# A change to a kernel

A Trainium2 kernel in raw Bass. Each change is traced through the code before it is run; then its result is given, and at the end why.

## The inputs

From the reference program:

~~~python
D_MODEL = 1024
BATCH = 1
SEQ = 256
DEPTH = 2
GRID_W = 64
CTX_LEN = 256
N_MIXERS = 4
D_FF = -(-8 * D_MODEL // (3 * 256)) * 256
DEEPNORM_ALPHA = (2 * DEPTH) ** 0.25
DEEPNORM_BETA = (8 * DEPTH) ** -0.25
LN_EPS = 1e-5
RMS_EPS = 1e-6
ROPE_BASE = 10000.0
CHUNK = 64
NEG_INF = -1e30
RET_HEADS = 4
RET_DK = D_MODEL // RET_HEADS
RET_DV = 2 * RET_DK
NA_HEADS = 16
NA_DH = D_MODEL // NA_HEADS
NA_WIN_ROWS = 8
NA_WIN_COLS = 16
NA_QBLOCK_W = 16
NA_BAND_W = NA_QBLOCK_W + NA_WIN_COLS
MLA_HEADS = 16
MLA_NOPE = 64
MLA_ROPE = 32
MLA_V = 64
MLA_Q_LORA = 512
MLA_KV_LORA = 256
MLA_QBLOCK = 128
HG_EXPAND = 128
HG_HEADS = D_MODEL // HG_EXPAND
HG_DI = D_MODEL // HG_HEADS
HG_FDIM = HG_HEADS * HG_EXPAND
DN_HEADS = 8
DN_HEAD_DIM = 128
DN_WIDTH = DN_HEADS * DN_HEAD_DIM
DN_CONV = 4
DN_CHUNK = 64
DA_HEADS = 12
DA_HEAD_DIM = 64
DA_WIDTH = DA_HEADS * DA_HEAD_DIM
DA_PATTERNS = ((128, 1), (512, 4), (2048, 16))
DA_BLOCK = 128
ALIBI_MAX_EXP = 8.0
D_FF_2 = 2816
N_ADA = 9
def setup_inputs(seed=0):
    out = dict(first_inputs(seed))
    for name, value in second_inputs(seed + 1).items():
        if name != "x":
            out[name + "_2"] = value
    return out
def setup_inputs(seed=0):
    import zlib
    import numpy as np
    out = dict(_drawn_inputs(seed))
    spreads = {}
    factors = {'ada_b': 5.332,
     'ln_g': 2.697,
     'na_rpb': 8.0,
     'ln_ffn1_2': 8.0,
     'ln_mix_2': 8.0,
     'ln_ffn2_2': 8.0,
     'a_log_2': 2.702,
     'dn_norm_2': 8.0,
     'final_norm_2': 2.832}
    for name, (base, spread) in spreads.items():
        noise = np.random.default_rng([zlib.crc32(name.encode()), seed]).standard_normal(out[name].shape)
        drawn = base * np.exp(spread * noise) if base else spread * noise
        out[name] = __import__('jax').numpy.asarray(drawn.astype(out[name].dtype))
    for name, factor in factors.items():
        out[name] = (out[name] * factor).astype(out[name].dtype)
    return out
~~~

## The kernel

This version passes the check below. Parts that the changes do not touch are left out, as marked.

~~~python
from contextlib import ExitStack, contextmanager
import numpy as np
import concourse.bass as bass
from concourse import mybir
F32 = mybir.dt.float32
F32R = mybir.dt.float32r
ALU = mybir.AluOpType
ACT = mybir.ActivationFunctionType
AX = mybir.AxisListType
P = 128
T = 256
D = 1024
KD = D // P
FF = 2816
KF = FF // P
ALPHA = float(4 ** 0.25)
# ... lines 17 to 22 stand in the diff
DN_H = 8
DA_H, DA_DH = 12, 64
DA_W = DA_H * DA_DH
NLEV = 7
TRI = 3 * P
IN_Z, IN_BA = 3 * D, 4 * D
IN_DA = IN_BA + 2 * DN_H
IN_GATE = IN_DA + 3 * DA_W
def shape_tables():
    p = np.arange(P)
    t = np.arange(T)
    ident = np.eye(P)
    ones = np.ones((P, P))
# ... lines 36 to 38 left out
    rows, cols = (t // GRID).astype(np.float32), (t % GRID).astype(np.float32)
# ... lines 40 to 58 left out
    for j in range(NLEV):
        b = 2 ** j
        s_, t_ = p[:, None], p[None, :]
# ... lines 62 to 65 left out
class Program:
    def __init__(self, nc, counted):
# ... lines 68 to 72 left out
        self.last = {}
# ... lines 74 to 76 left out
        for engine in ("pe", "dve", "act", "pool"):
            self.sem("done_" + engine, engine)
            self.last[engine] = ("done_" + engine,)
            self.sem("settled_" + engine)
        self.sem("settled_sp")
    def sem(self, name, owner=None):
        self.sems[name] = self.nc.alloc_semaphore(name)
        self.base[name] = 0
        self.owner[name] = owner
        return name
    def at(self, name):
        v = self.base[name]
        for label, var in self.loops:
            k = self.counted.get((label, name), 0)
            if k:
                v = var * k + v
        return (name, v)
    def now(self, engine):
        return [self.at(name) for name in self.last[engine]]
    def wait(self, engine, *values):
        for v in values:
            if v is not None and not (isinstance(v[1], int) and v[1] <= 0):
                self.eng[engine].wait_ge(self.sems[v[0]], v[1])
    def up(self, ins, name, n=1):
        ins.then_inc(self.sems[name], n)
        self.base[name] += n
        if self.owner[name]:
            self.last[self.owner[name]] = (name,)
        return self.at(name)
    def settle(self, engine):
        self.eng[engine].sem_inc(self.sems["settled_" + engine], 1)
    def do(self, engine, issue, *args, after=(), also=None, settled=False, **kw):
        self.wait(engine, *after)
        if settled:
            self.settle(engine)
        return self.up(issue(*args, **kw), also or "done_" + engine)
    def fence(self):
        now = {e: self.now(e) for e in self.last}
        for e in now:
            self.wait(e, *[v for o in now for v in now[o]])
    @contextmanager
    def loop(self, n):
        label = self.n_loops
        self.n_loops += 1
        before = dict(self.base)
        if self.loops:
            for e in self.eng:
                self.settle(e)
        for e, names in self.last.items():
            self.last[e] = tuple(dict.fromkeys(names + self.counted.get((label, "last", e), ())))
        with self.nc.Fori(0, n) as var:
            self.loops.append((label, var))
            yield var
            self.loops.pop()
        for e, names in self.last.items():
            self.counted[(label, "last", e)] = names
        for name in self.base:
            k = self.base[name] - before.get(name, 0)
            self.counted[(label, name)] = k
            self.base[name] = before.get(name, 0) + k * n
def build(nc, a, out, slopes, upto=99):
    p = Program(nc, slopes)
    V, S, G, TE, SY = nc.vector, nc.scalar, nc.gpsimd, nc.tensor, nc.sync
    fixed = ExitStack()
    def sb(stack, name, shape, dt=F32):
        return stack.enter_context(nc.sbuf_tensor(name, shape, dt))
# ... lines 143 to 145 left out
    raw = [sb(fixed, f"weights_raw{i}", [P, SLOT]) for i in range(RING)]
    w_hi = [sb(fixed, f"weights_hi{i}", [P, SLOT], F32R) for i in range(2)]
    w_lo = [sb(fixed, f"weights_lo{i}", [P, SLOT], F32R) for i in range(2)]
    h = sb(fixed, "hidden", [P, KD, T])[:, :, :]
    sq = sb(fixed, "squares", [P, KD, T])
    table0 = sb(fixed, "ident_ones", [P, 2 * P])
# ... lines 152 to 158 stand in the diff
    ret_dec = sb(fixed, "ret_decay", [P, 2 * RET_H])
    alog = sb(fixed, "a_log", [P, 2, DN_H])
    dtb = sb(fixed, "dt_bias", [P, 2, DN_H])
    banks = [nc.alloc_psum_tensor(f"bank{i}", [P, 512], F32) for i in range(8)]
    GB = [[banks[0], banks[1]], [banks[2], banks[3]]]
    AB = banks[4:8]
    arrived = [p.sem(f"weights_arrived{i}") for i in range(RING)]
    slot_read = [p.sem(f"slot_read{i}", "dve") for i in range(RING)]
# ... lines 167 to 173 stand in the diff
        p.wait("sp", p.at(slot_read[s]))
        off = 0
        for ap in parts:
            kc, c = ap.shape[1], ap.shape[2]
            tot = sum(x.shape[2] for x in parts)
            dst = raw[s][:, 0:kc * tot].rearrange("p (k c) -> p k c", k=kc)[:, :, off:off + c]
            p.up(SY.dma_start(dst, ap), arrived[s], 16)
            off += c
        return s, parts[0].shape[1] * off
    def stage(parts):
        s, n = load(parts)
        b = st["pair"]
        st["pair"] = 1 - b
        hi, lo, src = w_hi[b][:, 0:n], w_lo[b][:, 0:n], raw[s][:, 0:n]
        t = act(hi, src, ACT.Copy, after=[p.at(arrived[s]), p.at(used[b])])
# ... lines 189 to 194 stand in the diff
        w = [x[b][:, :].rearrange("p (k c) -> p k c", k=kc) if kc * (SLOT // kc) == SLOT
             else x[b][:, 0:kc * (SLOT // kc)].rearrange("p (k c) -> p k c", k=kc) for x in (w_hi, w_lo)]
        last = compute(w, GB[i], b)
        t = p.up(last, used[b])
        if not keep_set:
            st["set"] = 1 - i
# ... lines 201 to 205 left out
        TE.matmul(out_, l[0], r[0], start=first, stop=False)
        TE.matmul(out_, l[0], r[1], start=False, stop=False)
        return TE.matmul(out_, l[1], r[0], start=False, stop=last)
    def feature_major(out_, w, c0, act_, toks, kc=KD, k0=0, first=True, last=True):
        for k in range(kc):
            m = passes(out_, [x[:, k, c0:c0 + P] for x in w], [x[:, k0 + k, toks] for x in act_],
                       first and k == 0, last and k == kc - 1)
        return m
    def token_major(out_, w, c0, c1, act_, tok0, kc=KD):
        for k in range(kc):
# ... lines 216 to 229 stand in the diff
        for i in rest:
            if i + 1 < n:
                stage(parts(i + 1))
            one(i)
    def wv(ap):
        return ap.rearrange("(k p) n -> p k n", p=P)
# ... lines 236 to 243 stand in the diff
         a["ln_b"].rearrange("l j (k p) -> (l j k) p", p=P), a["final_norm_2"].rearrange("(k p) -> k p", p=P),
         a["dn_norm_2"]],
        [a["ada_b"].rearrange("l (k p) -> (l k) p", p=P)],
# ... lines 247 to 251 left out
    ]
    C_LNG, C_LNB, C_FIN, C_DNN = 24, 56, 88, 96
    vector_load(table0[:, :], a["table0"])
# ... lines 255 to 295 stand in the diff
        return p.up(m, "done_pe")
    def rsqrt(dst, src, scale, eps, after):
        t = dve(V.tensor_scalar, dst, src, scale, eps, ALU.mult, ALU.add, after=after)
        t = act(dst, dst, ACT.Sqrt, after=[t])
        return dve(V.reciprocal, dst, dst, after=[t])
    def bc(x, n):
        return x.unsqueeze(1).broadcast_to([P, n, x.shape[1]])
    def layer_norm(hx, gcol, bcol):
# ... lines 304 to 316 left out
        for k in range(KD):
            t = dve(V.tensor_scalar, hx[:, k, :], hx[:, k, :], gcol[:, k:k + 1], bcol[:, k:k + 1],
                    ALU.mult, ALU.add, after=[t2])
        return t
    def split_affine(x, scale, shift, hi, lo, tmp, after):
        th = act(hi, x, ACT.Identity, scale=scale, bias=shift, after=after, settled=True)
        t = dve(V.tensor_scalar, tmp, x, scale, shift, ALU.mult, ALU.add, after=after)
        return dve(V.tensor_tensor, lo, tmp, hi.bitcast(F32), ALU.subtract, after=[t, th])
# ... lines 325 to 331 stand in the diff
            prod = [sb(f, nm(), [P, T]) for _ in range(2)]
            def up_one(i):
                q = st["set"]
                b = st["staged"][0][1]
                w = wview(b, KD, T)
                def compute(_, bank, __):
                    for c in range(2):
                        m = feature_major(bank[0][:, c * T:(c + 1) * T], w, c * P, act_, slice(0, T))
                    return m
                def evacuate(bank, t, raised):
                    t1 = act(gate[q][:, :], bank[0][:, 0:T], ACT.Silu, after=[t])
                    t2 = dve(V.tensor_tensor, prod[q][:, :], gate[q][:, :], bank[0][:, T:2 * T], ALU.mult,
                             after=[t1], also=raised)
# ... lines 345 to 351 stand in the diff
            def parts(i, j):
                return [cols(wd[j % 2], i * 2 * P + (j // 2) * P, P)]
            def four(i, nxt):
                for j in range(4):
                    if j < 3:
                        stage(parts(i, j + 1))
                    elif nxt is not None:
                        stage(parts(nxt, 0))
                    w = wview(st["staged"][0][1], HK, P)
                    def compute(_, bank, __):
                        return feature_major(bank[0][:, (j // 2) * T:(j // 2 + 1) * T], w, 0, mid, slice(0, T),
                                             kc=HK, k0=(j % 2) * HK, first=j % 2 == 0, last=j % 2 == 1)
                    def evacuate(bank, t, raised):
                        out_one(i * 2, bank[0][:, 0:T], t, None)
                        out_one(i * 2 + 1, bank[0][:, T:2 * T], t, raised)
                    if j == 3:
                        slab(compute, evacuate)
# ... lines 369 to 417 stand in the diff
        with ExitStack() as f:
            af = [sb(f, nm(), [P, KD, T], F32R) for _ in range(2)]
            tmp = [sb(f, nm(), [P, T]) for _ in range(2)]
            for k in range(KD):
                t = split_affine(hx[:, k, :], cur[:, 4 * KD + k:4 * KD + k + 1], cur[:, 3 * KD + k:3 * KD + k + 1],
                                 af[0][:, k, :], af[1][:, k, :], tmp[k % 2][:, :], [*p.now("dve")])
            p.wait("pe", t)
            def out_one(c, psum, t, raised):
                hc = hx[:, bass.ds(c, 1), :].rearrange("p a t -> p (a t)")
                g_ = small[:, 0:1]
                t0 = dve(V.tensor_copy, g_, cur[:, bass.ds(c + 5 * KD, 1)], after=[*p.now("dve")])
# ... lines 429 to 478 stand in the diff
                    nxt = [cols(wi, hd * RET_DK + D, RET_DK)] if which == 0 else \
                          [cols(wi, hd * RET_DV + 2 * D, T)]
                    stage(nxt)
                    w = wview(st["staged"][0][1], KD, T)
# ... lines 483 to 499 left out
                for j in range(2):
# ... lines 501 to 509 left out
                    def evacuate(bank, t, raised):
                        for c in range(2):
                            dve(V.tensor_copy, v[:, 2 * c:2 * c + 2, j * T:(j + 1) * T],
                                bank[c][:, :].rearrange("p (a n) -> p a n", a=2), after=[t],
                                also=raised if c else None)
                    slab(compute, evacuate)
                lf = small[:, 16:17]
                lb = small[:, 17:18]
                t = dve(V.tensor_copy, lf, lg[:, bass.ds(hd, 1)], after=[*p.now("dve")])
# ... lines 519 to 526 stand in the diff
                tb = act(B, B, ACT.Exp, scale=lb, after=[t])
                t = dve(V.scalar_tensor_tensor, A, d2, float(T), A, ALU.is_ge, ALU.mult, after=[ta])
                t = dve(V.scalar_tensor_tensor, B, d2, float(T), B, ALU.is_le, ALU.mult, after=[tb])
                t = dve(V.tensor_tensor, self_, A, B, ALU.add, after=[t])
                ta = act(A, d2, ACT.Exp, scale=lf, after=[t])
                t = dve(V.tensor_scalar, B, d2, -2.0 * T, None, ALU.add, after=[t])
# ... lines 533 to 535 left out
                for i in range(4):
                    for c in range(2):
                        m = TE.matmul(AB[i // 2][:, (i % 2) * T:(i % 2 + 1) * T], k_[:, c, i * P:(i + 1) * P],
                                      q[:, c, 0:T], start=c == 0, stop=c == 1)
                for i in range(2):
                    for c in range(2):
                        m = TE.matmul(AB[2][:, i * T:(i + 1) * T], k_[:, c, T + i * P:T + (i + 1) * P],
# ... lines 543 to 553 stand in the diff
                        TE.matmul(AB[c][:, 0:T], v[:, i, c * P:(c + 1) * P], Pm[:, i, :], start=i == 0, stop=i == 3)
                    for i in range(2):
                        m = TE.matmul(AB[c][:, T:2 * T], v[:, 2 + i, c * P:(c + 1) * P], Pc[:, i, :],
                                      start=i == 0, stop=i == 1)
                    t = p.up(m, "done_pe")
# ... lines 559 to 564 left out
            with ExitStack() as g2:
# ... lines 566 to 568 left out
                for j in range(2):
# ... lines 570 to 575 left out
                    def evacuate(bank, t, raised):
                        for c in range(2):
# ... lines 578 to 580 left out
                            t1 = dve(V.tensor_tensor, A, A, o[:, n, :], ALU.mult, after=[t1],
                                     also=raised if c else None)
                            split(A, z[0][:, n, :], z[1][:, n, :], [t1])
                    slab(compute, evacuate)
                for j in range(4):
# ... lines 586 to 593 left out
                    def evacuate(bank, t, raised):
                        for c in range(2):
                            yc = y[:, 2 * j + c, :]
# ... lines 597 to 609 stand in the diff
            rows_out = [sb(f, nm(), [P, D]) for _ in range(2)]
            for tt in range(2):
                for q in range(2):
                    p.wait("pe", *p.now("dve"))
                    for k in range(4):
                        m = TE.transpose(AB[2 * tt + q][:, k * P:(k + 1) * P], src[:, 4 * q + k, tt * P:(tt + 1) * P], ident)
                    t = p.up(m, "done_pe")
                    t = dve(V.tensor_copy, rows_out[tt][:, q * 512:(q + 1) * 512], AB[2 * tt + q][:, :], after=[t])
                p.wait("sp", t)
                p.up(SY.dma_start(out[0, tt * P:(tt + 1) * P, :], rows_out[tt][:, :]), stored, 16)
            p.wait("sp", p.at(stored))
            p.wait("pool", p.at(bias_sem))
# ... lines 622 to 637 stand in the diff
        v = sb(f, nm(), [P, 4, P])
        U = sb(f, "na_bias", [P, 2, 6, GRID])
        pr = [sb(f, nm(), [P, 2 * T]) for _ in range(4)]
        PT = sb(f, "na_probs_t", [P, 2, 4, T])
        ob = sb(f, nm(), [P, T])
        u_sem = p.sem("na_bias_arrived")
        p.wait("pool", bias_t)
# ... lines 645 to 650 stand in the diff
                    p.up(G.dma_start(U[half * GRID:(half + 1) * GRID, e, :, :], src), u_sem, 16)
            tu = pool(G.tensor_tensor, out=U[:, :, :, :].rearrange("p e j k -> p (e j) k"),
                      in0=U[:, :, :, :].rearrange("p e j k -> p (e j) k"), in1=bc(colwin, 12), op=ALU.add,
                      after=[p.at(u_sem), tab_t])
            stage([cols(wq, hp * P, P), cols(wq, hp * P + D, P)])
# ... lines 656 to 660 left out
            def evacuate(bank, t, raised):
                t1 = act(k_[:, :], bank[1][:, :], ACT.Copy, after=[t])
                dve(V.tensor_scalar, q[:, :], bank[0][:, 0:T], (D // NA_H) ** -0.5, None, ALU.mult, after=[t, t1],
                    also=raised)
# ... lines 665 to 698 left out
            for e in range(2):
                r_ = slice(e * GRID, e * GRID + GRID)
                for s_ in range(4):
                    m = TE.matmul(AB[0][r_, 0:T], v[:, s_, r_], PT[:, e, s_, :], start=s_ == 0, stop=s_ == 3)
            t = p.up(m, "done_pe")
# ... lines 704 to 712 stand in the diff
        def residual(src, wvw, kc, hx, gate_cols, scale=None):
            def one(i):
                w = wview(st["staged"][0][1], kc, T)
                def compute(_, bank, __):
                    for c in range(2):
                        m = feature_major(bank[0][:, c * T:(c + 1) * T], w, c * P, src, slice(0, T), kc=kc)
                    return m
                def evacuate(bank, t, raised):
                    for c in range(2):
                        n = i * 2 + c
                        dve(V.scalar_tensor_tensor, hx[:, n, :], bank[0][:, c * T:(c + 1) * T],
                            gate_cols[:, n:n + 1], hx[:, n, :], ALU.mult, ALU.add, after=[t],
                            also=raised if c else None)
                slab(compute, evacuate)
# ... lines 727 to 732 left out
    dve(V.tensor_copy, h[:, :, :], hb[:, 0, :, :], after=[*p.now("dve")])
    p.fence()
    b1.close()
    if upto == 4:
        dump(h); return
# ... lines 738 to 744 stand in the diff
        off[0] += n
        return x
    da_dist, da_lnc, gt_m, le_m, incl, strict = (take(n) for n in (TRI, TRI, P, T, TRI, TRI))
    lev = [take(P) for _ in range(NLEV)]
# ... lines 749 to 764 stand in the diff
    def rms_scale(hx, dst):
        for q in range(2):
            t = act(sq[:, 4 * q:4 * q + 4, :], hx[:, 4 * q:4 * q + 4, :], ACT.Square, after=[*p.now("dve")])
# ... lines 768 to 777 left out
    def lv(ap, l, pat="l (k p) n -> l p k n"):
        return ap.rearrange(pat, p=P)[bass.ds(l, 1)].rearrange("l p k n -> p (l k) n")
    def macaron(l, j, wg, wu, wd):
        with ExitStack() as f:
            am = [sb(f, nm(), [P, KD, T], F32R) for _ in range(2)]
            tmp = [sb(f, nm(), [P, T]) for _ in range(2)]
            normed(h, j, am, tmp)
            def out_one(c, psum, t, raised):
                hc = h[:, bass.ds(c, 1), :].rearrange("p a t -> p (a t)")
                g_ = small[:, 0:1]
# ... lines 788 to 791 left out
    def mixer(l):
        with ExitStack() as f:
            u = [sb(f, nm(), [P, KD, T], F32R) for _ in range(2)]
            tmp = [sb(f, nm(), [P, T]) for _ in range(2)]
# ... lines 796 to 834 left out
            with ExitStack() as f2:
                vb = sb(f2, "dn_v_beta", [P, DN_H, 2, P])
                MT = sb(f2, "dn_m_t", [P, DN_H, TRI])
                Aqk = sb(f2, "dn_qk", [P, DN_H, TRI])
                with ExitStack() as f3:
# ... lines 840 to 900 left out
                    with ExitStack() as f4:
# ... lines 902 to 906 left out
                        with p.loop(DN_H) as hd:
# ... lines 908 to 932 left out
                            for n, mask in ((0, incl), (1, strict)):
                                dst = Aqk if n == 0 else MT
# ... lines 935 to 942 left out
                with ExitStack() as f3:
# ... lines 944 to 947 left out
                    fl = lambda x: x.rearrange("p a t -> p (a t)")
# ... lines 949 to 1028 left out
            def project(src, wvw, kc, dst):
                def one(i):
                    w = wview(st["staged"][0][1], kc, T)
                    def compute(_, bank, __):
                        for c in range(2):
                            m = feature_major(bank[0][:, c * T:(c + 1) * T], w, c * P, src, slice(0, T), kc=kc)
                        return m
                    def evacuate(bank, t, raised):
                        dve(V.tensor_copy, dst[:, 2 * i:2 * i + 2, :].rearrange("p a t -> p (a t)"), bank[0][:, :],
                            after=[t], also=raised)
                    slab(compute, evacuate)
# ... lines 1040 to 1048 left out
            with ExitStack() as f2:
# ... lines 1050 to 1053 left out
                bias = sb(f2, "da_bias", [P, 2, TRI])
# ... lines 1055 to 1058 left out
                def one(i):
                    w = wview(st["staged"][0][1], KD, T)
                    def compute(_, bank, __):
                        for tt in range(2):
                            m = token_major(bank[0][:, tt * T:(tt + 1) * T], w, 0, T, u, tt * P)
                        return m
                    def evacuate(bank, t, raised):
                        dve(V.tensor_copy, v[:, :, i * T:(i + 1) * T], bank[0][:, :].rearrange("p (a n) -> p a n", a=2),
                            after=[t], also=raised)
                    slab(compute, evacuate)
# ... lines 1069 to 1124 left out
            with ExitStack() as f2:
# ... lines 1126 to 1128 left out
                def one(i):
                    q_ = st["set"]
                    w = wview(st["staged"][0][1], KD, T)
                    def compute(_, bank, __):
                        for c in range(2):
                            m = feature_major(bank[0][:, c * T:(c + 1) * T], w, c * P, u, slice(0, T))
                        return m
                    def evacuate(bank, t, raised):
                        s_ = sg[q_]
                        t1 = act(s_[:, :], bank[0][:, :], ACT.Sigmoid, after=[t])
                        dve(V.tensor_tensor, mt_[q_][:, :], s_[:, 0:T], ya[:, i, :], ALU.mult, after=[t1], also=raised)
                        t1 = dve(V.tensor_tensor, s_[:, T:2 * T], s_[:, T:2 * T], yb[:, i, :], ALU.mult)
                        t1 = dve(V.tensor_tensor, mt_[q_][:, :], mt_[q_][:, :], s_[:, T:2 * T], ALU.add, after=[t1])
                        split(mt_[q_][:, :], mg[0][:, i, :], mg[1][:, i, :], [t1])
                    slab(compute, evacuate)
# ... lines 1144 to 1146 left out
                def two(i):
# ... lines 1148 to 1152 left out
                    def evacuate(bank, t, raised):
                        for c in range(2):
                            n = 2 * i + c
                            dve(V.scalar_tensor_tensor, h[:, n, :], bank[0][:, c * T:(c + 1) * T],
                                cur[:, 5 * KD + n:5 * KD + n + 1], h[:, n, :], ALU.mult, ALU.add, after=[t],
                                also=raised if c else None)
                    slab(compute, evacuate)
                stream(4, lambda i: [cols(wo, i * T, T)], two)
                p.fence()
# ... lines 1162 to 1175 stand in the diff
            if j != 1:
                dve(V.tensor_scalar, gt_, gt_, 0.5, None, ALU.mult, after=[t])
        p.fence()
# ... lines 1179 to 1205 left out
    for _ in range(2):
# ... lines 1207 to 1210 left out
~~~

## The check

Each version is built for the chip and then run in the instruction-level simulator with its race detector on. The run must end, and the outputs must be finite and agree with the reference within bounds. A version can fail by a data race, a semaphore race, a deadlock, NaN or inf, wrong values, a read of memory that it has not written, or a refusal by the build. The simulator fills memory that was never written with NaN and refuses most reads of bytes that still belong to an earlier tile.

## Change 1, to the kernel above

~~~diff
--- before.py
+++ after.py
@@ -17,6 +17,8 @@
 LN_EPS = 1e-5
 RMS_EPS = 1e-6
 RING = 4
+SIDE1 = 768
+SIDE2 = 1152
 SLOT = 2048
 RET_H, RET_DK, RET_DV = 4, 256, 512
 NA_H, NA_COLS, GRID = 16, 31, 64
@@ -152,7 +154,8 @@
     ident, ones = table0[:, 0:P], table0[:, P:2 * P]
     par = sb(fixed, "vectors", [P, 6, P])
     cact = sb(fixed, "silu_c", [P, 3 * KD])
-    mods = sb(fixed, "modulation", [P, 9 * KD, 2])
+    mods1 = sb(fixed, "modulation_1", [P, 2, 6 * KD, 2])
+    mods2 = sb(fixed, "modulation_2", [P, 2, 9 * KD])
     cur = sb(fixed, "modulation_now", [P, 9 * KD])
     stat = [sb(fixed, f"stat{i}", [P, 2 * T]) for i in range(3)]
     small = sb(fixed, "small", [P, 64])
@@ -167,7 +170,7 @@
     used = [p.sem(f"weights_used{i}", "pe") for i in range(2)]
     evac = [p.sem(f"evacuated{i}", "dve") for i in range(2)]
     vecs = p.sem("vectors_arrived")
-    st = {"slot": 0, "pair": 0, "set": 0, "staged": []}
+    st = {"slot": 0, "pair": 0, "set": 0, "staged": [], "side": []}
     def load(parts):
         s = st["slot"]
         st["slot"] = (s + 1) % RING
@@ -189,6 +192,8 @@
         dve(V.tensor_tensor, lo, src, hi.bitcast(F32), ALU.subtract, after=[t], also=slot_read[s])
         st["staged"].append((s, b, parts[0].shape[1]))
     def slab(compute, evacuate, keep_set=False):
+        if st["side"]:
+            st["side"].pop(0)()
         s, b, kc = st["staged"].pop(0)
         i = st["set"]
         p.wait("pe", p.at(slot_read[s]), p.at(evac[i]))
@@ -216,14 +221,17 @@
             m = passes(out_, [x[:, k, tok0:tok0 + P] for x in act_], [x[:, k, c0:c1] for x in w],
                        k == 0, k == kc - 1)
         return m
-    def stream(n, parts, one, m=RING):
+    def stream(n, parts, one, m=RING, side=None):
         turns = (n - 1) // m
         stage(parts(0))
         if turns >= 2:
             with p.loop(turns) as i:
+                finish = side(i) if side else None
                 for j in range(m):
                     stage(parts(i * m + (j + 1)))
                     one(i * m + j)
+                if finish:
+                    finish()
             rest = range(turns * m, n)
         else:
             rest = range(n)
@@ -236,8 +244,15 @@
     def cols(v, c0, n):
         return v[:, :, bass.ds(c0, n)]
     def vector_load(dst, src):
-        return p.up(G.dma_start(dst, src), vecs, 16)
-    rows = sb(fixed, "vector_rows", [P, P])
+        return p.up(SY.dma_start(dst, src), vecs, 16)
+    b1 = ExitStack()
+    hb = sb(b1, "hidden_both", [P, 2, KD, T])
+    t1tab = sb(b1, "table1", [P, 2 * T + 2 * T + GRID])
+    pad = sb(b1, "rpb_rows", [NA_H * 7, 2 * GRID])
+    side_w = [sb(b1, f"side_weights{i}", [P, SIDE2]) for i in range(2)]
+    side_acc = sb(b1, "side_sums", [P, 2 * SIDE1])
+    f0 = ExitStack()
+    rows = sb(f0, "vector_rows", [P, 6, P])
     groups = [
         [a["c"].rearrange("o (k p) -> (o k) p", p=P), a["c_ctx"].rearrange("(k p) -> k p", p=P),
          a["c_2"].rearrange("o (k p) -> (o k) p", p=P), a["ln_g"].rearrange("l j (k p) -> (l j k) p", p=P),
@@ -255,41 +270,77 @@
     vector_load(ret_dec[:, :], a["ret_decay"].rearrange("d h -> (d h)").partition_broadcast(P))
     vector_load(alog[:, :, :].rearrange("p l h -> p (l h)"), a["a_log_2"].rearrange("l h -> (l h)").partition_broadcast(P))
     vector_load(dtb[:, :, :].rearrange("p l h -> p (l h)"), a["dt_bias_2"].rearrange("l h -> (l h)").partition_broadcast(P))
+    tok = sb(f0, "tokens", [P, 2, 2, D])
+    x_in = p.sem("tokens_arrived")
     for g, srcs in enumerate(groups):
         r0 = 0
-        p.wait("pool", *p.now("pe"))
         for s_ in srcs:
-            n = s_.shape[0]
-            t = vector_load(rows[r0:r0 + n, :], s_)
-            r0 += n
-        p.wait("pe", t, *p.now("dve"))
-        t = p.do("pe", TE.transpose, AB[0][:, 0:r0], rows[0:r0, :], ident[0:r0, 0:r0])
-        dve(V.tensor_copy, par[:, g, 0:r0], AB[0][:, 0:r0], after=[t])
-    act(cact[:, :], par[:, 0, 0:3 * KD], ACT.Silu, after=[*p.now("dve")])
-    p.fence()
-    def ada(w, n_vec, c0, n_chunks, bias):
-        wk = w
-        def one(n):
-            s, _ = load([cols(wk, n * T, T)])
-            i = st["set"]
-            st["set"] = 1 - i
-            ws = raw[s][:, :].rearrange("p (k c) -> p k c", k=KD)
-            p.wait("pe", p.at(arrived[s]), p.at(evac[i]))
-            for cb in range(2):
+            vector_load(rows[r0:r0 + s_.shape[0], g, :], s_)
+            r0 += s_.shape[0]
+    for half, src in enumerate((a["x"], a["ctx"])):
+        p.up(SY.dma_start(tok[:, half, :, :], src[0].rearrange("(a p) n -> p a n", p=P)), x_in, 16)
+    p.wait("pe", p.at(vecs))
+    for g, srcs in enumerate(groups):
+        r0 = sum(s_.shape[0] for s_ in srcs)
+        t = p.do("pe", TE.transpose, AB[g % 4][:, 0:r0], rows[0:r0, g, :], ident[0:r0, 0:r0],
+                 after=[*p.now("dve")] if g >= 4 else [])
+        dve(V.tensor_copy, par[:, g, 0:r0], AB[g % 4][:, 0:r0], after=[t])
+        if g == 0:
+            act(cact[:, :], par[:, 0, 0:3 * KD], ACT.Silu, after=[*p.now("dve")])
+    for e in ("dve", "act"):
+        p.wait(e, p.at(vecs))
+    def ada_first(wk, dst, bias):
+        with ExitStack() as f:
+            row = sb(f, "modulation_rows", [2, 6 * D])
+            def one(n):
+                s, _ = load([cols(wk, n * T, T)])
+                i = st["set"]
+                st["set"] = 1 - i
+                ws = raw[s][:, :].rearrange("p (k c) -> p k c", k=KD)
+                p.wait("pe", p.at(arrived[s]), p.at(slot_read[(s - 2) % RING]))
                 for k in range(KD):
-                    rhs = cact[:, c0 + k:c0 + k + (n_vec - 1) * KD + 1:KD]
-                    m = TE.matmul(GB[i][0][:, cb * 2:cb * 2 + n_vec], ws[:, k, cb * P:(cb + 1) * P], rhs,
-                                  start=k == 0, stop=k == KD - 1)
+                    m = TE.matmul(GB[i][0][0:2, 0:T], cact[:, k:k + KD + 1:KD], ws[:, k, :], start=k == 0,
+                                  stop=k == KD - 1)
+                t = p.up(m, "done_pe")
+                dve(V.tensor_copy, row[:, bass.ds(n * T, T)], GB[i][0][0:2, 0:T], after=[t], also=slot_read[s])
+            p.wait("pe", *p.now("act"))
+            with p.loop(6 * KD // 2 // RING) as i:
+                for j in range(RING):
+                    one(i * RING + j)
+            p.wait("pe", *p.now("dve"))
+            for n in range(6 * KD):
+                m = TE.transpose(AB[0][:, 2 * n:2 * n + 2], row[:, n * P:(n + 1) * P], ident[0:2, 0:2])
             t = p.up(m, "done_pe")
-            for cb, raised in enumerate((slot_read[s], evac[i])):
-                dve(V.tensor_copy, mods[:, bass.ds(n * 2 + cb, 1), 0:n_vec].rearrange("p c v -> p (c v)"),
-                    GB[i][0][:, 2 * cb:2 * cb + n_vec], after=[t], also=raised)
-        with p.loop(n_chunks // 2 // RING) as i:
-            for j in range(RING):
-                one(i * RING + j)
-        for v in range(n_vec):
-            dve(V.tensor_tensor, mods[:, 0:n_chunks, v], mods[:, 0:n_chunks, v], bias, ALU.add,
-                after=[*p.now("dve")])
+            dve(V.tensor_tensor, dst, AB[0][:, 0:12 * KD].rearrange("p (n v) -> p n v", v=2),
+                bias.unsqueeze(2).broadcast_to([P, 6 * KD, 2]), ALU.add, after=[t])
+            p.fence()
+    side_in = [p.sem(f"side_arrived{i}") for i in range(2)]
+    side_read = [p.sem(f"side_read{i}", "dve") for i in range(2)]
+    def side_steps(wk, c0, width, vec_cols):
+        def step(k):
+            i = k % 2
+            buf = side_w[i][:, 0:width]
+            p.wait("sp", p.at(side_read[i]))
+            p.up(SY.dma_start(buf, wk[:, k, bass.ds(c0, width)]), side_in[i], 16)
+            p.wait("dve", p.at(side_in[i]), *p.now("dve"), *p.now("pe") if k == 0 else [])
+            for n, v in enumerate(vec_cols):
+                acc, c = side_acc[:, n * width:(n + 1) * width], cact[:, v + k:v + k + 1]
+                also = side_read[i] if n == len(vec_cols) - 1 else None
+                if k == 0:
+                    dve(V.tensor_scalar, acc, buf, c, None, ALU.mult, also=also)
+                else:
+                    dve(V.scalar_tensor_tensor, acc, buf, c, acc, ALU.mult, ALU.add, also=also)
+        return [lambda k=k: step(k) for k in range(KD)]
+    def side_finish(width, dst, bias):
+        n = width // P
+        p.wait("pe", *p.now("dve"))
+        for v in range(len(dst)):
+            for c in range(n):
+                m = TE.matmul(AB[3][:, v * n + c:v * n + c + 1], side_acc[:, v * width + c * P:v * width + (c + 1) * P], ones[:, 0:1],
+                              start=True, stop=True)
+        t = p.up(m, "done_pe")
+        for v, d_ in enumerate(dst):
+            dve(V.tensor_tensor, d_, AB[3][:, v * n:(v + 1) * n], bias, ALU.add, after=[t])
     def column_sums(bank, src, n, width):
         for k in range(n):
             m = TE.matmul(bank, ones, src(k), start=k == 0, stop=k == n - 1)
@@ -325,7 +376,7 @@
     def split(x, hi, lo, after, settled=False):
         th = act(hi, x, ACT.Copy, after=after, settled=settled)
         return dve(V.tensor_tensor, lo, x, hi.bitcast(F32), ALU.subtract, after=[th])
-    def feed_forward(gate_up, w_down, act_, out_one):
+    def feed_forward(gate_up, w_down, act_, out_one, side=None):
         with ExitStack() as f:
             mid = [sb(f, p_ + nm(), [P, KF, T], F32R) for p_ in ("ffn_hi", "ffn_lo")]
             gate = [sb(f, nm(), [P, T]) for _ in range(2)]
@@ -345,7 +396,8 @@
                     hi, lo = (x[:, bass.ds(i, 1), :].rearrange("p a t -> p (a t)") for x in mid)
                     split(prod[q][:, :], hi, lo, [t2], settled=True)
                 slab(compute, evacuate)
-            stream(KF, lambda i: [cols(g_, i * P, P) for g_ in gate_up], up_one)
+            stream(KF, lambda i: [cols(g_, i * P, P) for g_ in gate_up], up_one, m=2 * RING if side else RING,
+                   side=side)
             HK = KF // 2
             wd = [w_down[:, 0:HK, :], w_down[:, HK:KF, :]]
             p.wait("pe", *p.now("dve"))
@@ -369,49 +421,53 @@
                     else:
                         slab(compute, None, keep_set=True)
             stage(parts(0, 0))
-            with p.loop(KD // 2 - 1) as i:
-                four(i, i + 1)
-            four(KD // 2 - 1, None)
+            if side:
+                for i in range(KD // 2):
+                    if i % 2 == 0:
+                        finish = side(2 + i // 2)
+                    four(i, i + 1 if i < KD // 2 - 1 else None)
+                    if i % 2:
+                        finish()
+            else:
+                with p.loop(KD // 2 - 1) as i:
+                    four(i, i + 1)
+                four(KD // 2 - 1, None)
     names = [0]
     def nm():
         names[0] += 1
         return f"tmp{names[0]}"
-    b1 = ExitStack()
-    hb = sb(b1, "hidden_both", [P, 2, KD, T])
-    t1tab = sb(b1, "table1", [P, 2 * T + 2 * T + GRID])
     cosT, sinT, dist, colwin = t1tab[:, 0:T], t1tab[:, T:2 * T], t1tab[:, 2 * T:4 * T], t1tab[:, 4 * T:4 * T + GRID]
-    tab_t = vector_load(t1tab[:, :], a["table1"])
+    tab_t = p.up(SY.dma_start(t1tab[:, :], a["table1"]), p.sem("table1_arrived"), 16)
     pad_d = nc.dram_tensor("rpb_padded", [NA_H, 7, 2 * GRID], F32)
     exp_d = nc.dram_tensor("rpb_expanded", [GRID, NA_H * 7, GRID], F32)
     bias_sem = p.sem("bias_tables")
-    with ExitStack() as f:
-        pad = sb(f, "rpb_rows", [NA_H * 7, 2 * GRID])
-        t = pool(G.memset, pad[:, :], 0.0)
-        p.wait("pool", t)
-        for hh in range(NA_H):
-            t = p.up(G.dma_start(pad[hh * 7:hh * 7 + 7, GRID - 16:GRID - 16 + NA_COLS], a["na_rpb"][hh, 4:11, :]),
-                     bias_sem, 16)
-        p.wait("pool", t)
-        t = p.up(G.dma_start(pad_d[:, :, :].rearrange("h j c -> (h j) c"), pad[:, :]), bias_sem, 16)
-        p.wait("pool", t)
-        with p.loop(GRID) as c:
-            p.up(G.dma_start(exp_d[bass.ds(c, 1), :, :].rearrange("o r c -> (o r) c"),
-                             pad_d[:, :, bass.ds(GRID - 1 - c, GRID)].rearrange("h j c -> (h j) c")), bias_sem, 16)
-        bias_t = p.at(bias_sem)
-        tok = sb(f, "tokens", [P, D])
-        for half, src in enumerate((a["x"], a["ctx"])):
-            for tt in range(2):
-                p.wait("pool", *p.now("pe"))
-                ti = vector_load(tok[:, :], src[0, tt * P:(tt + 1) * P, :])
-                for q in range(2):
-                    p.wait("pe", ti, *p.now("dve"))
-                    for k in range(4):
-                        m = TE.transpose(AB[q][:, k * P:(k + 1) * P], tok[:, (4 * q + k) * P:(4 * q + k + 1) * P], ident)
-                    t = p.up(m, "done_pe")
-                    dve(V.tensor_copy, hb[:, half, 4 * q:4 * q + 4, tt * P:(tt + 1) * P],
-                        AB[q][:, :].rearrange("p (k t) -> p k t", k=4), after=[t])
-        p.fence()
-    def tail(layer, half, w13, w2):
+    t = pool(G.memset, pad[:, :], 0.0)
+    p.wait("pool", t)
+    for hh in range(NA_H):
+        t = p.up(G.dma_start(pad[hh * 7:hh * 7 + 7, GRID - 16:GRID - 16 + NA_COLS], a["na_rpb"][hh, 4:11, :]),
+                 bias_sem, 16)
+    p.wait("pool", t)
+    t = p.up(G.dma_start(pad_d[:, :, :].rearrange("h j c -> (h j) c"), pad[:, :]), bias_sem, 16)
+    p.wait("pool", t)
+    with p.loop(GRID) as c:
+        p.up(G.dma_start(exp_d[bass.ds(c, 1), :, :].rearrange("o r c -> (o r) c"),
+                         pad_d[:, :, bass.ds(GRID - 1 - c, GRID)].rearrange("h j c -> (h j) c")), bias_sem, 16)
+    bias_t = p.at(bias_sem)
+    p.wait("pe", p.at(x_in))
+    for half in range(2):
+        for tt in range(2):
+            for q in range(2):
+                bank = AB[2 * tt + q]
+                p.wait("pe", *p.now("dve"))
+                for k in range(4):
+                    m = TE.transpose(bank[:, k * P:(k + 1) * P], tok[:, half, tt, (4 * q + k) * P:(4 * q + k + 1) * P],
+                                     ident)
+                t = p.up(m, "done_pe")
+                dve(V.tensor_copy, hb[:, half, 4 * q:4 * q + 4, tt * P:(tt + 1) * P],
+                    bank[:, :].rearrange("p (k t) -> p k t", k=4), after=[t])
+    p.fence()
+    f0.close()
+    def tail(layer, half, w13, w2, side=None):
         hx = sb_half(half)
         gb = lambda c, j: par[:, 0, c + (layer * 2 + j) * KD:c + (layer * 2 + j + 1) * KD]
         t = layer_norm(hx, gb(C_LNG, 0), gb(C_LNB, 0))
@@ -429,50 +485,54 @@
                 t0 = dve(V.tensor_scalar, hc, hc, ALPHA, None, ALU.mult)
                 dve(V.scalar_tensor_tensor, hc, psum, g_, hc, ALU.mult, ALU.add, after=[t, t0], also=raised)
             w13v = wv(w13)
-            feed_forward([w13v[:, :, 0:FF], w13v[:, :, FF:2 * FF]], wv(w2), af, out_one)
+            feed_forward([w13v[:, :, 0:FF], w13v[:, :, FF:2 * FF]], wv(w2), af, out_one, side)
         layer_norm(hx, gb(C_LNG, 1), gb(C_LNB, 1))
         p.fence()
-    half_var = [None]
     def sb_half(half):
         return hb[:, bass.ds(half, 1), :, :].rearrange("p a k t -> p (a k) t")
-    def modulation_of(vec):
-        t = dve(V.tensor_copy, cur[:, :], mods[:, :, bass.ds(vec, 1)].rearrange("p c v -> p (c v)"),
+    def modulation_of(layer, vec):
+        t = dve(V.tensor_copy, cur[:, 0:6 * KD], mods1[:, layer, :, bass.ds(vec, 1)].rearrange("p c v -> p (c v)"),
                 after=[*p.now("dve")])
         for c in (1, 4):
             t = dve(V.tensor_scalar, cur[:, c * KD:(c + 1) * KD], cur[:, c * KD:(c + 1) * KD], 1.0, None, ALU.add,
                     after=[t])
         return t
-    t_mod0 = dve(V.memset, mods[:, :, :], 0.0)
-    p.wait("dve", t_mod0)
-    def both_modulated(am, tmp):
+    def both_modulated(layer, am, tmp):
         for half in range(2):
-            t = modulation_of(half)
+            t = modulation_of(layer, half)
             p.wait("act", t)
             for k in range(KD):
                 sl = slice(half * T, (half + 1) * T)
                 split_affine(hb[:, half, k, :], cur[:, KD + k:KD + k + 1], cur[:, k:k + 1],
                              am[0][:, k, sl], am[1][:, k, sl], tmp[k % 2][:, :], [t])
             p.fence()
-    ada(wv(a["ada_w"][0]), 2, 0, 6 * KD, par[:, 1, 0:6 * KD])
+    ada_first(wv(a["ada_w"][0]), mods1[:, 0, :, :], par[:, 1, 0:6 * KD])
     with ExitStack() as f:
         am = [sb(f, nm(), [P, KD, 2 * T], F32R) for _ in range(2)]
         y = sb(f, "mixer_out", [P, KD, 2 * T])
-        tmp = [sb(f, nm(), [P, 2 * T]) for _ in range(2)]
-        both_modulated(am, [x[:, 0:T] for x in tmp])
+        tmp = stat[1:3]
+        both_modulated(0, am, [x[:, 0:T] for x in tmp])
         dve(V.memset, y[:, :, :], 0.0)
         lg = small[:, 8:16]
         t = act(lg, ret_dec[:, :], ACT.Exp, after=[p.at(vecs)])
         dve(V.tensor_scalar, lg, lg, -1.0, None, ALU.mult, after=[t])
+        Pc = sb(f, "ret_probs_ctx", [P, 2, T])
         Pm = sb(f, "ret_probs", [P, 4, T])
-        Pc = sb(f, "ret_probs_ctx", [P, 2, T])
-        Dm = sb(f, "ret_decays", [P, 4, T])
         o = sb(f, "ret_out", [P, 4, 2 * T])
         p.fence()
         wi = wv(a["ret_w_in"])
         with p.loop(RET_H) as hd:
+            nq = SIDE1 // P
+            for g_ in range(2):
+                s_ = side_steps(wv(a["ada_w"][1]), (hd * 2 + g_) * SIDE1, SIDE1, (0, KD))
+                st["side"] += [lambda x=x, y=y: (x(), y()) for x, y in zip(s_[::2], s_[1::2])]
+                end = lambda g_=g_: side_finish(
+                    SIDE1, [mods1[:, 1, bass.ds((hd * 2 + g_) * nq, nq), v_:v_ + 1].rearrange("p n v -> p (n v)")
+                            for v_ in range(2)], par[:, 1, bass.ds((hd * 2 + g_) * nq + 6 * KD, nq)])
+                if g_ == 0:
+                    st["side"].append(end)
             with ExitStack() as g1:
-                q = sb(g1, nm(), [P, 2, 2 * T])
-                k_ = sb(g1, nm(), [P, 2, 2 * T])
+                q, k_ = (h[:, 4 * i:4 * i + 4, :].rearrange("p (c a) t -> p c (a t)", a=2) for i in range(2))
                 v = sb(g1, nm(), [P, 4, RET_DV])
                 stage([cols(wi, hd * RET_DK, RET_DK)])
                 for which, dst in enumerate((q, k_)):
@@ -519,8 +579,8 @@
                 t = dve(V.tensor_scalar, lb, lg[:, bass.ds(hd + RET_H, 1)], -1.0, None, ALU.mult)
                 A, B = tmp[0][:, :], tmp[1][:, :]
                 d2 = dist
-                self_ = Dm[:, 0:2, :].rearrange("p a t -> p (a t)")
-                cross = Dm[:, 2:4, :].rearrange("p a t -> p (a t)")
+                self_ = Pm[:, 0:2, :].rearrange("p a t -> p (a t)")
+                cross = Pm[:, 2:4, :].rearrange("p a t -> p (a t)")
                 t = dve(V.tensor_scalar, A, d2, -float(T), 0.0, ALU.add, ALU.max, after=[t])
                 ta = act(A, A, ACT.Exp, scale=lf, after=[t])
                 t = dve(V.tensor_scalar, B, d2, -float(T), 0.0, ALU.add, ALU.min)
@@ -543,11 +603,11 @@
                                       q[:, c, T:2 * T], start=c == 0, stop=c == 1)
                 t = p.up(m, "done_pe")
                 fl = lambda x: x.rearrange("p a t -> p (a t)")
+                dve(V.scalar_tensor_tensor, fl(Pc[:, :, :]), AB[2][:, :], RET_DK ** -0.5, self_, ALU.mult, ALU.mult,
+                    after=[t])
                 for i in range(2):
-                    dve(V.scalar_tensor_tensor, fl(Pm[:, 2 * i:2 * i + 2, :]), AB[i][:, :], RET_DK ** -0.5,
-                        fl(Dm[:, 2 * i:2 * i + 2, :]), ALU.mult, ALU.mult, after=[t])
-                t = dve(V.scalar_tensor_tensor, fl(Pc[:, :, :]), AB[2][:, :], RET_DK ** -0.5, self_,
-                        ALU.mult, ALU.mult)
+                    t = dve(V.scalar_tensor_tensor, fl(Pm[:, 2 * i:2 * i + 2, :]), AB[i][:, :], RET_DK ** -0.5,
+                            fl(Pm[:, 2 * i:2 * i + 2, :]), ALU.mult, ALU.mult)
                 p.wait("pe", t)
                 for c in range(4):
                     for i in range(4):
@@ -597,13 +657,15 @@
                             dve(V.tensor_tensor, yc, yc, bank[c][:, :], ALU.add, after=[t],
                                 also=raised if c else None)
                     slab(compute, evacuate)
+            assert not st["side"]
+            end()
             p.fence()
         for half in range(2):
             hx = hb[:, half, :, :]
             t = dve(V.tensor_scalar, hx, hx, ALPHA, None, ALU.mult, after=[*p.now("dve")])
             for k in range(KD):
                 dve(V.scalar_tensor_tensor, hx[:, k, :], y[:, k, half * T:(half + 1) * T],
-                    mods[:, 2 * KD + k, half:half + 1], hx[:, k, :], ALU.mult, ALU.add, after=[t])
+                    mods1[:, 0, 2 * KD + k, half:half + 1], hx[:, k, :], ALU.mult, ALU.add, after=[t])
         p.fence()
     def dump(src):
         with ExitStack() as f:
@@ -622,16 +684,24 @@
     stored = p.sem("stored")
     if upto == 1:
         dump(hb[:, 0, :, :]); return
+    SW = 9 * D // 8
+    def side2(layer, block):
+        assert not st["side"]
+        st["side"] = side_steps(wv(a["ada_w_2"][layer]), block * SW, SW, (2 * KD,))
+        n = SW // P
+        def finish():
+            assert not st["side"]
+            side_finish(SW, [mods2[:, layer, bass.ds(block * n, n)]], par[:, 2 + layer, bass.ds(block * n, n)])
+        return finish
     with p.loop(2) as half:
-        modulation_of(half)
-        tail(0, half, a["ffn_w13"][0], a["ffn_w2"][0])
+        modulation_of(0, half)
+        tail(0, half, a["ffn_w13"][0], a["ffn_w2"][0], lambda q: side2(0, half * 4 + q))
     if upto == 2:
         dump(hb[:, 0, :, :]); return
-    ada(wv(a["ada_w"][1]), 2, 0, 6 * KD, par[:, 1, 6 * KD:12 * KD])
     with ExitStack() as f:
         am = [sb(f, nm(), [P, KD, 2 * T], F32R) for _ in range(2)]
         tmp = [sb(f, nm(), [P, T]) for _ in range(2)]
-        both_modulated(am, [x[:, :] for x in tmp])
+        both_modulated(1, am, [x[:, :] for x in tmp])
         oc = [sb(f, nm(), [P, KD, T], F32R) for _ in range(2)]
         q = sb(f, nm(), [P, T])
         k_ = sb(f, nm(), [P, 2 * T])
@@ -645,6 +715,7 @@
         ex = exp_d[:, :, :].rearrange("c (g e j) k -> g c e j k", g=NA_H // 2, e=2)
         wq = wv(a["na_w_qkv"])
         with p.loop(NA_H // 2) as hp:
+            finish = side2(1, hp)
             for half in range(2):
                 for e in range(2):
                     src = ex[bass.ds(hp, 1), :, e, 1 - half:7 - half, :].rearrange("g c j k -> c (g j) k")
@@ -704,9 +775,12 @@
             t = dve(V.tensor_copy, ob[:, :], AB[0][:, 0:T], after=[t])
             hi, lo = (x[:, bass.ds(hp, 1), :].rearrange("p a t -> p (a t)") for x in oc)
             split(ob[:, :], hi, lo, [t], settled=True)
+            while st["side"]:
+                st["side"].pop(0)()
+            finish()
             p.fence()
         hx = hb[:, 0, :, :]
-        modulation_of(0)
+        modulation_of(1, 0)
         dve(V.tensor_scalar, hx, hx, ALPHA, None, ALU.mult, after=[*p.now("dve")])
         p.wait("dve", *p.now("dve"))
         p.wait("pe", *p.now("dve"))
@@ -738,7 +812,7 @@
     b2 = ExitStack()
     NT2 = TRI * 2 + P + T + TRI * 2 + NLEV * P + DA_H
     t2tab = sb(b2, "table2", [P, NT2])
-    tab2 = vector_load(t2tab[:, :], a["table2"])
+    tab2 = p.up(SY.dma_start(t2tab[:, :], a["table2"]), p.sem("table2_arrived"), 16)
     off = [0]
     def take(n):
         x = t2tab[:, off[0]:off[0] + n]
@@ -749,16 +823,13 @@
     slope = take(DA_H)
     for e in ("dve", "act", "pool", "pe"):
         p.wait(e, tab2)
-    adab = sb(b2, "ada_bias", [P, 2, 9 * KD])
     lng = sb(b2, "norm_gains", [P, 2, 3, KD])
     convw = sb(b2, "conv_taps", [P, 2, 4, 3, DN_H])
     for l in range(2):
-        dve(V.tensor_copy, adab[:, l, :], par[:, 2 + l, 0:9 * KD])
         dve(V.tensor_copy, lng[:, l, :, :], par[:, 2, 9 * KD:15 * KD].rearrange("p (j l k) -> p l j k", j=3, l=2)[:, l])
         dve(V.tensor_copy, convw[:, l, :, :, :].rearrange("p j x h -> p (j x h)"), par[:, 4 + l, 0:96])
     dnn = par[:, 0, C_DNN:C_DNN + 2]
     gl = sb(b2, "gains_now", [P, 3, KD])
-    bias_now = sb(b2, "ada_bias_now", [P, 9 * KD])
     dnn_now = sb(b2, "dn_norm_now", [P, 1])
     cw_l = sb(b2, "conv_now", [P, 4, 3, DN_H])
     p.fence()
@@ -1162,14 +1233,12 @@
     n_layers = 2
     with p.loop(n_layers) as l:
         one_l = bass.ds(l, 1)
-        dve(V.tensor_copy, bias_now[:, :], adab[:, one_l, :].rearrange("p a n -> p (a n)"))
         dve(V.tensor_copy, gl[:, :, :], lng[:, one_l, :, :].rearrange("p a j k -> p (a j) k"))
         dve(V.tensor_copy, cw_l[:, :, :, :].rearrange("p j x h -> p (j x h)"),
             convw[:, one_l, :, :, :].rearrange("p a j x h -> p (a j x h)"))
         t = dve(V.tensor_copy, dnn_now[:, :], dnn[:, one_l])
         p.wait("dve", t)
-        ada(lv(a["ada_w_2"], l), 1, 2 * KD, 9 * KD, bias_now[:, :])
-        t = dve(V.tensor_copy, cur[:, :], mods[:, :, 0], after=[*p.now("dve")])
+        t = dve(V.tensor_copy, cur[:, :], mods2[:, one_l, :].rearrange("p a n -> p (a n)"), after=[*p.now("dve")])
         for j in range(3):
             sc_, gt_ = cur[:, (3 * j + 1) * KD:(3 * j + 2) * KD], cur[:, (3 * j + 2) * KD:(3 * j + 3) * KD]
             dve(V.scalar_tensor_tensor, sc_, sc_, 1.0, gl[:, j, :], ALU.add, ALU.mult, after=[t])
~~~

### Trace

1. Hunks in order.
 - Constants `SIDE1` and `SIDE2`. `mods` splits into `mods1` [P,2,48,2] and `mods2` [P,2,72].
 - `st["side"]` is added, and `slab` pops one side step. `stream` gains `side`.
 - `vector_load` moves from `G` to `SY`. `b1` opens earlier, with `pad`, `side_w` and `side_acc`. `rows` and `tok` live in `f0`.
 - Prologue transposes go over AB[0..3]. `ada_first` uses GB[i][0], AB[0] and `slot_read`.
 - `side_steps` and `side_finish` use `side_in`, `side_read` and AB[3].
 - `feed_forward` gets m=8 and unrolled `four`. Table 1 gets its own semaphore.
 - Retention: `q`, `k_` alias `h`, `tmp` is `stat[1:3]`, and `Dm` folds into `Pm`.
 - The neighbourhood loop runs `side2(1, hp)`.
 - `table2` goes on SP with its own semaphore. `adab` and `bias_now` go away, and the last loop reads `mods2`.

2. Prologue. All `vecs` DMAs are counted together, and PE, DVE and ACT wait for the total `p.at(vecs)`, so no partial count is relied on. For g=4, 5 the banks AB[0], AB[1] are reused after `p.now("dve")`. `tok` is covered by `x_in` = 32. `f0.close()` follows a fence, and both tiles' DMAs have been waited for by then.

3. `ada_first`: is `slot_read[(s - 2) % RING]` the right guard for GB[i][0]? Chunk 0 waits for 0. Chunk 2 (s=2, i=0) waits for slot_read[0] = 1, which is chunk 0's copy. Trip 1, j=0 (chunk 4) waits for slot_read[2] = 1, chunk 2's copy. The last chunk 23 (s=3) waits for slot_read[1] = 6, chunk 21's copy. Correct. 6 trips x 4 x 256 = 6144 columns. The 48 transposes fill AB[0] columns 0..95, and the bias [P,48,2] matches.

4. Side steps. Step k waits for `side_read[i]` on SP, loads, and DVE waits for `side_in[i]`. Each buffer has one DMA in flight, so 16 per load is unambiguous. The in-place sum waits for `p.now("dve")`. At k=0 `p.now("pe")` holds DVE behind the earlier `side_finish` reads. The ones-matmul sums partitions, which gives the dot product.

5. Counts. Retention queues 4 pairs, one finish, 4 pairs: 9 entries. The printed structure suggests 2+2+2+4 = 10 slabs, so the assert holds if the omitted q/k lines have one slab each. Tail: `turns` = 21//8 = 2, 8 slabs a trip; then 2 x 4 slabs per block in `four`. That makes 4 blocks a half and 8 in all, 8 x 9 = 72 columns. The neighbourhood loop drains leftovers explicitly and also covers 8 blocks. m=8 keeps slot, pair and set unchanged per trip.

6. Folding `Dm` into `Pm`: does anything need `self_` after it is overwritten? `Pc` now reads `self_` first, then i=0 and i=1 rewrite their own ranges in place. The returned `t` is the last write, and DVE is strict FIFO. The old last reader is moved ahead, so values are right.

7. Space, in bytes. Fixed: 65536+16384+1024+3072+96+768+576+288+6144+256+160 = 94304. `b1`: 16384+4352+512+9216+6144 = 36608, total 130912. Retention adds 32768+16384+2048+4096+8192 = 194400. With a presumed z pair of 16384 it is 210784 against about 212,800; the z lines are left out. Neighbourhood: 130912+76800 = 207712. Tail: 198496. No overflow is shown.

8. Table 1 now has its own semaphore, and the `vecs` wait at `lg` no longer covers it. The printed wait on `tab_t` is Pool's. The `dist` reads print no such wait, but the rope lines before them on DVE are left out, so this stays undecided.

9. `table2`: who orders its write against the tile that held those bytes? The old line was `tab2 = vector_load(t2tab[:, :], a["table2"])` on `G`. Pool is one of the engines in `self.last`, and the sequence is `dve(V.tensor_copy, h[:, :, :], hb[:, 0, :, :], ...)`, `p.fence()`, `b1.close()`, then the load. `fence` makes Pool wait for that DVE copy. The new line is `p.up(SY.dma_start(t2tab[:, :], a["table2"]), ...)`.

10. Does `fence` hold SP? It loops over `now = {e: self.now(e) for e in self.last}`. `self.last` is filled for "pe", "dve", "act" and "pool"; SP gets only `self.sem("settled_sp")`, and `up` touches owners only. No `p.wait("sp", ...)` stands between `b1.close()` and the DMA; those in `dump` are on an untaken path.

11. Do the bytes overlap? `hb` is the first tile of `b1`, and `t2tab` the first of `b2`; with the freed stack range reused both start at the same offset, about 94304. `NT2` = 768+128+256+768+896+12 = 2828 floats = 11312 bytes. `hb[:, 0]` is the first 8192 of these, exactly what the final copy reads.

12. Could SP's earlier waits order it anyway? Its last load waits only for `slot_read[s]`, the split of the weights four loads back. After that come the last w_down slabs, whose `out_one` reads and writes `hc` in `hb`, the second `layer_norm` and the copy to `h`. SP waits for none of them. A loop's end does not help: `loop` puts no wait there, and `four(KD//2-1, None)` and the norm come after it. So the DMA write runs beside DVE accesses to `hb`, unordered. The later waits on `tab2` protect only consumers of the new table.

13. `stored`, `u_sem` and the `mods2` reads: both layers' 72 columns are written before the last loop, in the first tail and the neighbourhood loop, with fences between. No further fault there.

14. Weighing: the missing SP wait before the `table2` load depends on no unseen line beyond ordinary reuse of freed space, and SP reaches it early on practically every schedule. The table 1 question is earlier but undecided, and would be the same class. The forecast is a data race on the bytes of `hb` reused by `t2tab`.

Verdict before the run: it fails with a data race (chance of passing: 9 in 100).

### Result

The version failed with a data race.

~~~text
RaceCondition: Single-core race (core 0)
READ(hidden_both) without proper synchronization with prior op WRITE(table2) that updates table2_arrived to 16, but this READ only waited on table2_arrived >= 0. The prior op is SDMA packets on HWDGE queue of SP (qSPDynamicHW) engines 0,1,2,3,4,5,6,7,8,9,10,11,12,13,14,15 (#486 on engine 0).
Prior Instruction I-7868 :  SP DMACopy out=[dt.float32@table2_set:[[2828, 128], [1, 2828]]] in=[dt.float32@in_table2_set:[[2828, 128], [1, 2828]]] queue=qSPDynamicHW mode=Copy oob_is_err=True cce_op=AluOpType.bypass single_packet=False ant_dge_precooked=True  update:S[table2_arrived]+=16
Current Instruction I-7561 : DVE TensorScalarPtr out=[dt.float32@hidden_both_set:R[DVE_tmp_7559][[4096, 128], [1, 256]]] in=[dt.float32@hidden_both_set:R[DVE_tmp_7559][[4096, 128], [1, 256]], 1.4142135623730951] op0=AluOpType.mult reverse0=False op1=AluOpType.bypass reverse1=False apply_transpose=False is_tensor_scalar_addr=False is_scalar_tensor_tensor=False is_tensor_tensor_scan=False negate_second_output=False  update:S[done_dve]++1
~~~

## Trying a fix

Steps 9 to 12 found this fault. The message's WRITE(table2), I-7868, is SP's `dma_start` into `t2tab`; READ(hidden_both), I-7561, is DVE's multiply by ALPHA = 1.4142135623730951, and waited only for `table2_arrived` >= 0. SP must wait for the final DVE copy, which follows every earlier access.

~~~diff
--- before.py
+++ after.py
@@ -813,4 +813,5 @@
     NT2 = TRI * 2 + P + T + TRI * 2 + NLEV * P + DA_H
     t2tab = sb(b2, "table2", [P, NT2])
+    p.wait("sp", *p.now("dve"))
     tab2 = p.up(SY.dma_start(t2tab[:, :], a["table2"]), p.sem("table2_arrived"), 16)
     off = [0]
~~~

The wait names the count of the copy from `hb` to `h`. That copy is DVE's last use of `hb`, behind the fence that ends the tail, so the write is ordered after ACT's reads too. No weights are needed by that copy beyond loads already issued, so no deadlock is expected, and no space or count changes. The remaining risk is a fault in the last loop that this race hid; the table 1 reads passed earlier in the run without a report. Chance of passing: 84 in 100.

The patched version passed the check.

The run confirms that the wait cures the race: SP now writes the table after the last DVE copy from `hb`. One engine's count is enough, and the pass shows no fault behind it. The move to SP stays; given up is any overlap of this load, and of SP's later ones, with the tail. `fence` could cover SP instead. The fence that ends `tail` is printed; that a call of `tail` comes just before the copy rests on left-out lines. The patched version was not run on a chip.

## Why change 1 failed

A DMA into reused bytes must wait for their last users on the compute engines; the rule comes from the code and the message. Before the change, `vector_load` issued this load on `G`, and Pool is a key of `self.last`, so `p.fence()` held it behind DVE. On a chip the unordered load could replace live activations: the Trainium skill's architecture overview says that engines synchronise only through semaphores.

The trace in hindsight. The forecast was right. Steps 9 and 10 decided it, and step 12 ruled out an indirect order; all three hold. The recounted sums hold too: 2828 floats, 11312 and 8192 bytes, 94304, 130912, 194400, 207712 and 198496.

Step 7 presumed the z pair, and step 5 presumed the slab count from left-out lines. Step 12 assumed a last tail whose call is not printed; the message fits it. Step 8's doubt over table 1 is settled for the simulator only: the patched version leaves those lines alone and passes.

To carry over. When a DMA into space freed by a closed stack moves to another issuing engine, check that the fence before it covers the new engine, or that some other wait orders the DMA after the last users of the bytes. Here `fence` covered only the keys of `self.last`, and SP was not among them.
